# A change to a kernel

A Trainium2 kernel in Tile. Each change is traced through the code before it is run; then its result is given, and at the end why.

## The inputs

From the reference program:

~~~python
D_MODEL = 1024
BATCH = 1
SEQ = 512
DEPTH = 1
D_MIX = D_MODEL
ATT_HEADS = 8
ATT_KV_HEADS = 2
ATT_HEAD_DIM = 64
WINDOW = 128
ATT_BLOCK = 128
GLA_HEADS = 4
GLA_DK = 64
GLA_DV = 128
GLA_GATE_RANK = 16
GLA_TAU = 16.0
GLA_CHUNK = 64
PEER_HEADS = 8
PEER_QDIM = 256
N_KEYS = 128
N_EXPERTS = N_KEYS * N_KEYS
PEER_TOPK = 16
PEER_BLOCK = 128
NORM_EPS = 1e-6
ATT_Q_W = ATT_HEADS * ATT_HEAD_DIM
ATT_KV_W = ATT_KV_HEADS * ATT_HEAD_DIM
GLA_QK_W = GLA_HEADS * GLA_DK
GLA_V_W = GLA_HEADS * GLA_DV
IN_SIZES = (ATT_Q_W, ATT_KV_W, ATT_KV_W, GLA_QK_W, GLA_QK_W, GLA_V_W, GLA_V_W, GLA_GATE_RANK)
IN_WIDTH = sum(IN_SIZES)
kernel_name = "hymba_swa_sink_gla_peer_adaln"
_drawn_inputs = setup_inputs
def setup_inputs(seed: int = 0) -> dict:
    key = jax.random.key(seed)
    ks = jax.random.split(key, 20)
    f32 = jnp.float32
    nrm = lambda k, shape, s: jax.random.normal(k, shape, f32) * s
    L = DEPTH
    return {
        "x": nrm(ks[0], (BATCH, SEQ, D_MODEL), 1.0),
        "c": nrm(ks[1], (BATCH, D_MODEL), 1.0),
        "w_ada": nrm(ks[2], (L, D_MODEL, 6 * D_MODEL), 0.5 * D_MODEL ** -0.5),
        "b_ada": nrm(ks[3], (L, 6 * D_MODEL), 0.02),
        "norm1_w": 1.0 + nrm(ks[4], (L, D_MODEL), 0.02),
        "w_in": nrm(ks[5], (L, D_MODEL, IN_WIDTH), D_MODEL ** -0.5),
        "attn_sinks": nrm(ks[6], (L, ATT_HEADS), 0.5),
        "gla_gate_up": nrm(ks[7], (L, GLA_GATE_RANK, GLA_QK_W), GLA_GATE_RANK ** -0.5),
        "gla_gate_bias": nrm(ks[8], (L, GLA_QK_W), 0.1),
        "gla_norm_w": 1.0 + nrm(ks[9], (L, GLA_DV), 0.02),
        "w_out": nrm(ks[10], (L, D_MIX, D_MODEL), D_MIX ** -0.5),
        "norm2_w": 1.0 + nrm(ks[11], (L, D_MODEL), 0.02),
        "peer_wq": nrm(ks[12], (L, D_MODEL, PEER_HEADS * PEER_QDIM), D_MODEL ** -0.5),
        "peer_subkeys": nrm(ks[13], (L, PEER_HEADS, 2, N_KEYS, PEER_QDIM // 2), (PEER_QDIM // 2) ** -0.5),
        "peer_u": nrm(ks[14], (L, N_EXPERTS, D_MODEL), D_MODEL ** -0.5),
        "peer_v": nrm(ks[15], (L, N_EXPERTS, D_MODEL), (PEER_HEADS * PEER_TOPK) ** -0.5),
        "final_norm_w": 1.0 + nrm(ks[16], (D_MODEL,), 0.02),
    }
def setup_inputs(seed=0):
    import zlib
    import numpy as np
    out = dict(_drawn_inputs(seed))
    spreads = {}
    factors = {'b_ada': 3.9,
     'norm1_w': 8.0,
     'attn_sinks': 180.879,
     'gla_gate_bias': 8.0,
     'gla_norm_w': 8.0,
     'norm2_w': 8.0,
     'peer_wq': 3.964,
     'peer_subkeys': 3.954,
     'peer_u': 4.394,
     'peer_v': 3.926,
     'final_norm_w': 24.939}
    for name, (base, spread) in spreads.items():
        noise = np.random.default_rng([zlib.crc32(name.encode()), seed]).standard_normal(out[name].shape)
        drawn = base * np.exp(spread * noise) if base else spread * noise
        out[name] = __import__('jax').numpy.asarray(drawn.astype(out[name].dtype))
    for name, factor in factors.items():
        out[name] = (out[name] * factor).astype(out[name].dtype)
    return out
~~~

## The kernel

This version passes the check below.

~~~python
from contextlib import ExitStack
import concourse.bass as bass
import concourse.tile as tile
from concourse import mybir
from concourse._compat import with_exitstack
F32 = mybir.dt.float32
FR = mybir.dt.float32r
BF = mybir.dt.bfloat16
I32 = mybir.dt.int32
U32 = mybir.dt.uint32
AF = mybir.ActivationFunctionType
OP = mybir.AluOpType
AX = mybir.AxisListType
PSUM = bass.MemoryType.PSUM
P = 128
D = 1024
KD = 8
NT = 4
T = 512
EPS = 1e-6
NEG = -1.0e30
FMIN = -3.4028234663852886e38
TAU = 16.0
NL = 7
DENSE = (0, 1, 2)
TD = 128 * len(DENSE)
GB = 3
TG = 16
NGRP = TD // TG
@with_exitstack
def peer_block_kernel(ctx: ExitStack, tc: tile.TileContext, a: dict, out: bass.AP, dbg=None):
    nc = tc.nc
    dbg = dbg or {}
    def dump(name, t):
        if name in dbg:
            nc.sync.dma_start(dbg[name], t)
    cp = ctx.enter_context(tc.tile_pool(name="cp", bufs=1, side="left"))
    st = ctx.enter_context(tc.tile_pool(name="st", bufs=1, side="left"))
    dr = ctx.enter_context(tc.tile_pool(name="dr", bufs=1, space=bass.MemoryType.DRAM))
    ps = ctx.enter_context(tc.tile_pool(name="ps", bufs=2, space=PSUM, side="left"))
    nc.scalar.preload_act_table_set("natural_log_exp_and_others")
    ring = {}
    def raw(shape, name):
        return st.tile(shape, F32, tag="raw", bufs=3, name=name)
    def hilo(src, shape, name, lo_eng):
        pool, bufs = ring["hl"]
        hi = pool.tile(shape, FR, tag="hi", bufs=bufs, name=name + "h")
        lo = pool.tile(shape, FR, tag="lo", bufs=bufs, name=name + "l")
        nc.scalar.activation(hi, src, AF.Copy)
        lo_eng.tensor_tensor(lo, src, hi, OP.subtract)
        return hi, lo
    def mm3(acc, lh, ll, rh, rl, start, stop):
        nc.tensor.matmul(acc, lh, rh, start=start, stop=False)
        nc.tensor.matmul(acc, lh, rl, start=False, stop=False)
        nc.tensor.matmul(acc, ll, rh, start=False, stop=stop)
    def bcast_load(t, src, n):
        nc.sync.dma_start(t, bass.AP(tensor=src.tensor, offset=src.offset, ap=[[0, P], [1, n]]))
    def rstd_of(pool, ss, n, w, name):
        m = pool.tile([P, w], F32, name=name + "m", tag="rsm", bufs=2)
        y = pool.tile([P, w], F32, name=name + "y", tag="rsy", bufs=2)
        t = pool.tile([P, w], F32, name=name + "t", tag="rst", bufs=2)
        nc.vector.tensor_scalar(m, ss, 1.0 / n, EPS, op0=OP.mult, op1=OP.add)
        nc.scalar.activation(y, m, AF.Ln)
        nc.scalar.activation(y, y, AF.Exp, scale=-0.5)
        nc.vector.tensor_tensor(t, y, y, OP.mult)
        nc.vector.tensor_tensor(t, t, m, OP.mult)
        nc.vector.tensor_scalar(t, t, -0.5, 1.5, op0=OP.mult, op1=OP.add)
        nc.vector.tensor_tensor(y, y, t, OP.mult)
        return y
    cT = cp.tile([P, KD], F32, name="cT")
    nc.sync.dma_start(cT, a["cT"])
    vec = cp.tile([P, 48 + 8 + 8 + 2], F32, name="vec")
    nc.sync.dma_start(vec, a["vecT"])
    badaT, n1T, n2T, gbT = vec[:, 0:48], vec[:, 48:56], vec[:, 56:64], vec[:, 64:66]
    xin = []
    for q in range(2):
        xr = raw([P, 2, D], f"xr{q}")
        nc.sync.dma_start(xr, a["x"][q * 256:(q + 1) * 256, :].rearrange("(n p) d -> p n d", p=P))
        xin += [xr[:, 0, :], xr[:, 1, :]]
    iop = cp.tile([P, P], I32, name="iop")
    nc.gpsimd.iota(iop, pattern=[[1, P]], base=0, channel_multiplier=-1)
    ident = cp.tile([P, P], F32, name="ident")
    nc.vector.tensor_scalar(ident, iop, 0.0, None, op0=OP.is_equal)
    ion = cp.tile([P, P], F32, name="ion")
    nc.gpsimd.iota(ion, pattern=[[1, P]], base=0, channel_multiplier=0, allow_small_or_imprecise_dtypes=True)
    iob = cp.tile([P, 16], BF, name="iob")
    nc.vector.tensor_copy(iob, ion[:, :16])
    ones = cp.tile([P, P], F32, name="ones")
    nc.vector.memset(ones, 1.0)
    sink = cp.tile([P, 8], F32, name="sink")
    gnw = cp.tile([P, P], F32, name="gnw")
    modT = cp.tile([P, 48], F32, name="modT")
    if dbg:
        nc.vector.memset(modT, 0.0)
    gate1b = cp.tile([P, D], F32, name="gate1b")
    gate2b = cp.tile([P, D], F32, name="gate2b")
    aT = cp.tile([P, 2, KD], F32, name="aT")
    scs = cp.tile([P, KD], F32, name="scs")
    x1d = dr.tile([NT, P, D], F32, name="x1d")
    fps = ExitStack()
    psf = fps.enter_context(tc.tile_pool(name="psf", bufs=6, space=PSUM, side="right"))
    def bank(name):
        return psf.tile([P, 512], F32, tag="b", name=name)
    frG_s, frT_s, frA_s = ExitStack(), ExitStack(), ExitStack()
    frG = frG_s.enter_context(tc.tile_pool(name="frG", bufs=1, side="right"))
    frT = frT_s.enter_context(tc.tile_pool(name="frT", bufs=1, side="right"))
    frA = frA_s.enter_context(tc.tile_pool(name="frA", bufs=1, side="right"))
    ring["hl"] = (frA, 3)
    qT = frT.tile([P, 4, T], F32, name="qT")
    kT = frT.tile([P, T], F32, name="kT")
    vN = frT.tile([P, NT, P], F32, name="vN")
    gqT = frG.tile([P, 2, T], F32, name="gqT")
    gkT = frG.tile([P, 2, T], F32, name="gkT")
    laT = frG.tile([P, 2, T], F32, name="laT")
    gv = frG.tile([P, NT, 512], F32, name="gv")
    gg = frG.tile([P, NT, 512], F32, name="gg")
    glrT = frG.tile([16, T], F32, name="glrT")
    gup = frG.tile([16, 256], F32, name="gup")
    nc.scalar.activation(scs, cT, AF.Exp, scale=-1.0)
    nc.vector.tensor_scalar(scs, scs, 1.0, None, op0=OP.add)
    nc.vector.reciprocal(scs, scs)
    nc.vector.tensor_tensor(scs, scs, cT, OP.mult)
    def mod_part(v):
        acc = frA.tile([P, D], F32, tag="m4", bufs=2, name=f"macc{v}")
        for k2 in range(0, KD, 2):
            w = raw([P, 2, D], f"wa{v}_{k2}")
            nc.sync.dma_start(w, a["w_ada"][k2 * P:(k2 + 2) * P, v * D:(v + 1) * D].rearrange("(k p) d -> p k d", p=P))
            for i in range(2):
                k = k2 + i
                if k == 0:
                    nc.vector.tensor_scalar(acc, w[:, i, :], scs[:, 0:1], None, op0=OP.mult)
                else:
                    nc.vector.scalar_tensor_tensor(acc, w[:, i, :], scs[:, k:k + 1], acc, op0=OP.mult, op1=OP.add)
        if v in (2, 5):
            dst = gate1b if v == 2 else gate2b
            for q in range(2):
                qs = slice(q * 512, (q + 1) * 512)
                pb = bank(f"gb{v}{q}")
                nc.tensor.matmul(pb, ones, acc[:, qs], start=True, stop=True)
                nc.vector.tensor_tensor(dst[:, qs], dst[:, qs], pb, OP.add)
        else:
            pb = bank(f"mt{v}")
            for i in range(KD):
                nc.tensor.matmul(pb[:, i:i + 1], acc[:, i * P:(i + 1) * P], ones[:, 0:1], start=True, stop=True)
            nc.vector.tensor_tensor(modT[:, v * 8:v * 8 + 8], pb[:, 0:8], badaT[:, v * 8:v * 8 + 8], OP.add)
            if v in (1, 4):
                nc.vector.scalar_tensor_tensor(aT[:, v // 3, :], modT[:, v * 8:v * 8 + 8], 1.0,
                                               n1T if v == 1 else n2T, op0=OP.add, op1=OP.mult)
    def norm_stats(src, n, pool, tag, bufs, name):
        sq = pool.tile([P, D], F32, tag=tag, bufs=bufs, name=f"sq{name}{n}")
        ss = pool.tile([P, 1], F32, tag="ss", bufs=2, name=f"ss{name}{n}")
        nc.scalar.activation(sq, src, AF.Square, accum_out=ss)
        return rstd_of(pool, ss, float(D), 1, f"r{name}{n}")
    xn = [(gv if n < 2 else gg).rearrange("p a b -> p (a b)")[:, (n % 2) * D:(n % 2 + 1) * D] for n in range(NT)]
    for n in range(NT):
        r = norm_stats(xin[n], n, frA, "m4", 2, "a")
        nc.vector.tensor_scalar(xn[n], xin[n], r, None, op0=OP.mult)
    mod_part(0)
    mod_part(1)
    bcast_load(sink, a["sinks"], 8)
    bcast_load(gnw, a["gnw"], P)
    nc.sync.dma_start(gup, a["gup"])
    hTh = frA.tile([P, KD, T], FR, name="hTh")
    hTl = frA.tile([P, KD, T], FR, name="hTl")
    for k in range(KD):
        pt = bank(f"xt{k}")
        for n in range(NT):
            nc.tensor.transpose(pt[:, n * P:(n + 1) * P], xn[n][:, k * P:(k + 1) * P], ident)
        h32 = frA.tile([P, T], F32, tag="h32", bufs=2, name=f"h32_{k}")
        nc.scalar.activation(h32, pt, AF.Identity, bias=modT[:, k:k + 1], scale=aT[:, 0, k:k + 1])
        nc.scalar.activation(hTh[:, k, :], h32, AF.Copy)
        nc.vector.tensor_tensor(hTl[:, k, :], h32, hTh[:, k, :], OP.subtract)
        if "hT" in dbg:
            nc.sync.dma_start(dbg["hT"][k], h32)
    def load_group(src, g, w, name, engs):
        r = raw([P, KD, w], f"{name}{g}")
        nc.sync.dma_start(r, src)
        parts = []
        for s in range(2):
            parts.append(hilo(r[:, 4 * s:4 * s + 4, :], [P, 4, w], f"{name}{g}_{s}", engs[s]))
        return lambda k: (parts[k // 4][0][:, k % 4, :], parts[k // 4][1][:, k % 4, :])
    IN_ENG = (nc.vector, nc.gpsimd)
    def proj_T(g, dests):
        w = load_group(a["w_in"][g], g, 256, "wi", IN_ENG)
        for s in range(2):
            pt = bank(f"pj{g}{s}")
            for k in range(KD):
                h, l = w(k)
                mm3(pt, h[:, s * P:(s + 1) * P], l[:, s * P:(s + 1) * P], hTh[:, k, :], hTl[:, k, :],
                    k == 0, k == KD - 1)
            nc.scalar.activation(dests[s], pt, AF.Copy)
    def proj_N(g, dst, col):
        w = load_group(a["w_in"][g], g, 256, "wi", IN_ENG)
        for n in range(0, NT, 2):
            pt = bank(f"pn{g}{n}").rearrange("p (a b) -> p a b", a=2)
            for s in range(2):
                for k in range(KD):
                    h, l = w(k)
                    mm3(pt[:, s, :], hTh[:, k, (n + s) * P:(n + s + 1) * P], hTl[:, k, (n + s) * P:(n + s + 1) * P],
                        h, l, k == 0, k == KD - 1)
            nc.scalar.activation(dst[:, n:n + 2, col:col + 256], pt, AF.Copy)
    proj_T(0, (qT[:, 0, :], qT[:, 1, :]))
    proj_T(1, (qT[:, 2, :], qT[:, 3, :]))
    vT = frA.tile([P, T], F32, tag="h32", bufs=2, name="vT")
    proj_T(2, (kT, vT))
    pv = bank("pv")
    for n in range(NT):
        nc.tensor.transpose(pv[:, n * P:(n + 1) * P], vT[:, n * P:(n + 1) * P], ident)
    nc.scalar.activation(vN.rearrange("p a b -> p (a b)"), pv, AF.Copy)
    am = frT.tile([P, 256], F32, name="am")
    nc.vector.memset(am, 0.0)
    nc.gpsimd.affine_select(am[:, :P], am[:, :P], pattern=[[1, P]], compare_op=OP.is_gt, fill=NEG,
                            base=0, channel_multiplier=-1)
    nc.gpsimd.affine_select(am[:, P:], am[:, P:], pattern=[[-1, P]], compare_op=OP.is_ge, fill=NEG,
                            base=0, channel_multiplier=1)
    mixA = [frG.tile([P, 4, P], F32, name=f"mixA{n}") for n in range(NT)]
    def attention(n):
        W = P if n == 0 else 256
        nh = W // P
        k0 = max(n - 1, 0) * P
        mask = am[:, 256 - W:]
        po = bank(f"po{n}")
        for jj in range(2):
            sS = frT.tile([P, 4, W], F32, tag="sS", bufs=2, name=f"sS{n}{jj}")
            hs = slice(4 * jj, 4 * jj + 4)
            for j in range(2):
                for s in range(2):
                    pa = bank(f"sc{n}{jj}{j}{s}")
                    r = slice(s * 64, s * 64 + 64)
                    nc.tensor.matmul(pa[:, :W], qT[r, 2 * jj + j, n * P:(n + 1) * P], kT[r, k0:k0 + W],
                                     start=True, stop=True)
                    nc.vector.scalar_tensor_tensor(sS[:, 2 * j + s, :], pa[:, :W], 0.125, mask,
                                                   op0=OP.mult, op1=OP.add)
            mx = frT.tile([P, 4], F32, tag="mx", bufs=2, name=f"mx{n}{jj}")
            nmx = frT.tile([P, 4], F32, tag="nmx", bufs=2, name=f"nmx{n}{jj}")
            Z = frT.tile([P, 4], F32, tag="Z", bufs=2, name=f"Z{n}{jj}")
            es = frT.tile([P, 4], F32, tag="es", bufs=2, name=f"es{n}{jj}")
            nc.vector.tensor_reduce(mx, sS, axis=AX.X, op=OP.max)
            nc.vector.tensor_tensor(mx, mx, sink[:, hs], OP.max)
            nc.vector.tensor_scalar(nmx, mx, -1.0, None, op0=OP.mult)
            for h in range(4):
                nc.scalar.activation(sS[:, h, :], sS[:, h, :], AF.Exp, bias=nmx[:, h:h + 1], accum_out=Z[:, h:h + 1])
            nc.vector.tensor_tensor(es, sink[:, hs], mx, OP.subtract)
            nc.scalar.activation(es, es, AF.Exp)
            nc.vector.tensor_tensor(Z, Z, es, OP.add)
            nc.vector.reciprocal(Z, Z)
            for h in range(4):
                nc.vector.tensor_scalar(sS[:, h, :], sS[:, h, :], Z[:, h:h + 1], None, op0=OP.mult)
            per = 4 // nh
            for hp in range(0, 4, per):
                PT = frT.tile([P, per, nh, P], F32, tag="PT", bufs=2, name=f"PT{n}{jj}{hp}")
                pt = bank(f"pt{n}{jj}{hp}").rearrange("p (a b c) -> p a b c", a=per, b=nh)
                for i in range(per):
                    for b in range(nh):
                        nc.tensor.transpose(pt[:, i, b, :], sS[:, hp + i, b * P:(b + 1) * P], ident)
                nc.scalar.activation(PT, pt, AF.Copy)
                for i in range(per):
                    j, s = divmod(hp + i, 2)
                    for b in range(nh):
                        nc.tensor.matmul(po[s * 64:s * 64 + 64, (2 * jj + j) * P:(2 * jj + j + 1) * P],
                                         vN[:, n - nh + 1 + b, s * 64:s * 64 + 64], PT[:, i, b, :],
                                         start=(b == 0), stop=(b == nh - 1))
        nc.scalar.activation(mixA[n].rearrange("p a b -> p (a b)"), po, AF.Copy)
    for n in range(NT):
        attention(n)
    wg = raw([P, KD, 16], "wglr")
    nc.sync.dma_start(wg, a["w_glr"])
    wgh, wgl = hilo(wg, [P, KD, 16], "wglr", nc.vector)
    pg = bank("pglr")
    for k in range(KD):
        mm3(pg[:16, :], wgh[:, k, :], wgl[:, k, :], hTh[:, k, :], hTl[:, k, :], k == 0, k == KD - 1)
    nc.scalar.activation(glrT, pg[:16, :], AF.Copy)
    for j in range(2):
        pz = bank(f"pz{j}")
        nc.tensor.matmul(pz, gup[:, j * P:(j + 1) * P], glrT, start=True, stop=True)
        z = laT[:, j, :]
        e = frA.tile([P, T], F32, tag="h32", bufs=2, name=f"e{j}")
        nc.scalar.activation(z, pz, AF.Identity, bias=gbT[:, j:j + 1])
        nc.scalar.activation(e, z, AF.Abs)
        nc.scalar.activation(e, e, AF.Exp, scale=-1.0)
        nc.scalar.activation(e, e, AF.Ln, bias=1.0)
        nc.vector.scalar_tensor_tensor(z, z, 0.0, e, op0=OP.min, op1=OP.subtract)
        nc.vector.tensor_scalar(z, z, 1.0 / TAU, None, op0=OP.mult)
    proj_T(3, (gqT[:, 0, :], gqT[:, 1, :]))
    proj_T(4, (gkT[:, 0, :], gkT[:, 1, :]))
    lm = frG.tile([P, NL + 1, P], F32, name="lm")
    ia = frA.tile([P, P], I32, tag="h32", bufs=2, name="ia")
    ib = frA.tile([P, P], I32, tag="h32", bufs=2, name="ib")
    nc.gpsimd.iota(ia, pattern=[[1, P]], base=0, channel_multiplier=0)
    nc.gpsimd.iota(ib, pattern=[[0, P]], base=0, channel_multiplier=1)
    xf = frG.tile([P, P], F32, name="xf")
    nc.vector.tensor_tensor(ia, ia, ib, OP.bitwise_xor)
    nc.vector.tensor_copy(xf, ia)
    nc.vector.tensor_scalar(lm[:, NL, :], iop, 0.0, None, op0=OP.is_gt)
    nc.vector.tensor_tensor(xf, xf, lm[:, NL, :], OP.mult)
    for L in range(NL):
        m = 64 >> L
        nc.vector.tensor_scalar(lm[:, L, :], xf, float(m), None, op0=OP.is_ge)
        nc.vector.scalar_tensor_tensor(lm[:, L, :], xf, float(2 * m), lm[:, L, :], op0=OP.is_lt, op1=OP.mult)
    nc.vector.tensor_copy(lm[:, NL, :], ident)
    sm = frG.tile([P, 256], F32, name="sm")
    nc.vector.memset(sm, 1.0)
    nc.vector.memset(sm.rearrange("p (a b) -> p a b", a=2)[:, :, 0:1], 0.0)
    S = [frG.tile([P, 2, P], F32, name=f"S{j}") for j in range(2)]
    for j in range(2):
        nc.gpsimd.memset(S[j], 0.0)
    def gla_prep(n):
        tsl = slice(n * P, (n + 1) * P)
        b = frG.tile([P, 256], F32, tag="b", bufs=1, name=f"b{n}")
        q = frG.tile([P, 256], F32, tag="q", bufs=1, name=f"q{n}")
        k = frG.tile([P, 256], F32, tag="k", bufs=1, name=f"k{n}")
        v2 = lambda t: t.rearrange("p (j t) -> p j t", j=2)
        nc.vector.tensor_copy(v2(b), laT[:, :, tsl])
        nc.vector.tensor_tensor_scan(b, sm, b, 0.0, op0=OP.mult, op1=OP.add)
        nc.vector.tensor_scalar(v2(q), gqT[:, :, tsl], 0.125, None, op0=OP.mult)
        nc.vector.tensor_copy(v2(k), gkT[:, :, tsl])
        E = frG.tile([P, NL + 2, 256], F32, tag="E", bufs=1, name=f"E{n}")
        half = lambda t, m: t.rearrange("p (g w) -> p g w", w=2 * m)
        for L in range(NL):
            m = 64 >> L
            bv, ev = half(b, m), half(E[:, L, :], m)
            ref = bv[:, :, m - 1:m].to_broadcast([P, 128 // m, m])
            nc.vector.tensor_tensor(ev[:, :, :m], ref, bv[:, :, :m], OP.subtract)
            nc.vector.tensor_tensor(ev[:, :, m:], bv[:, :, m:], ref, OP.subtract)
        nc.vector.tensor_tensor(v2(E[:, NL, :]), v2(b)[:, :, P - 1:P].to_broadcast([P, 2, P]), v2(b), OP.subtract)
        nc.vector.tensor_copy(E[:, NL + 1, :], b)
        nc.scalar.activation(E, E, AF.Exp)
        for L in range(NL):
            m = 64 >> L
            ev = half(E[:, L, :], m)
            nc.gpsimd.tensor_tensor(ev[:, :, m:], ev[:, :, m:], half(q, m)[:, :, m:], OP.mult)
            nc.gpsimd.tensor_tensor(ev[:, :, :m], ev[:, :, :m], half(k, m)[:, :, :m], OP.mult)
        kl = frG.tile([P, 256], F32, tag="kl", bufs=1, name=f"kl{n}")
        qe = frG.tile([P, 256], F32, tag="qe", bufs=1, name=f"qe{n}")
        el = frG.tile([P, 2], F32, tag="el", bufs=2, name=f"el{n}")
        nc.vector.tensor_tensor(kl, E[:, NL, :], k, OP.mult)
        nc.vector.tensor_tensor(qe, E[:, NL + 1, :], q, OP.mult)
        nc.vector.tensor_copy(el, v2(E[:, NL + 1, :])[:, :, P - 1])
        return q, k, E, kl, qe, el
    def gla_scores(n, q, k, E):
        at = []
        for h in range(4):
            j, s = divmod(h, 2)
            r = slice(s * 64, s * 64 + 64)
            cs = slice(j * P, (j + 1) * P)
            MM = frG.tile([P, NL + 1, P], F32, tag="MM", bufs=1, name=f"MM{n}{h}")
            for half in range(2):
                pa = bank(f"pa{n}{h}{half}").rearrange("p (a b) -> p a b", a=4)
                for i in range(4):
                    L = 4 * half + i
                    if L < NL:
                        nc.tensor.matmul(pa[:, i, :], E[r, L, cs], E[r, L, cs], start=True, stop=True)
                    else:
                        nc.tensor.matmul(pa[:, i, :], k[r, cs], q[r, cs], start=True, stop=True)
                nc.vector.tensor_tensor(MM[:, 4 * half:4 * half + 4, :], pa, lm[:, 4 * half:4 * half + 4, :], OP.mult)
            t = frG.tile([P, P], F32, tag="at", bufs=5, name=f"at{n}{h}")
            nc.vector.tensor_reduce(t, MM.rearrange("p l t -> p t l"), axis=AX.X, op=OP.add)
            at.append(t)
        return at
    def gla_out(n, at, kl, qe, el, mixG):
        go = bank(f"go{n}")
        for h in range(4):
            j, s = divmod(h, 2)
            gsl = slice(h * P, (h + 1) * P)
            if n > 0:
                nc.tensor.matmul(go[:, gsl], qe[:, j * P:(j + 1) * P], S[j][:, s, :], start=True, stop=False)
            nc.tensor.matmul(go[:, gsl], at[h], gv[:, n, gsl], start=(n == 0), stop=True)
        if n < NT - 1:
            pk = bank(f"pk{n}")
            for j in range(2):
                nc.tensor.transpose(pk[:, j * P:(j + 1) * P], kl[:, j * P:(j + 1) * P], ident)
            kn = frG.tile([P, 256], F32, tag="kn", bufs=1, name=f"kn{n}")
            nc.scalar.activation(kn, pk[:, :256], AF.Copy)
            pS = bank(f"pS{n}")
            for h in range(4):
                j, s = divmod(h, 2)
                nc.tensor.matmul(pS[s * 64:s * 64 + 64, j * P:(j + 1) * P], kn[:, h * 64:(h + 1) * 64],
                                 gv[:, n, h * P:(h + 1) * P], start=True, stop=True)
            for h in range(4):
                j, s = divmod(h, 2)
                r = slice(s * 64, s * 64 + 64)
                nc.vector.scalar_tensor_tensor(S[j][r, s, :], S[j][r, s, :], el[r, j:j + 1],
                                               pS[r, j * P:(j + 1) * P], op0=OP.mult, op1=OP.add)
        gs = frG.tile([P, 512], F32, tag="gs", bufs=1, name=f"gs{n}")
        sq = frG.tile([P, P], F32, tag="gsq", bufs=1, name=f"gsq{n}")
        ss = frG.tile([P, 4], F32, tag="gss", bufs=2, name=f"gss{n}")
        for h in range(4):
            nc.scalar.activation(sq, go[:, h * P:(h + 1) * P], AF.Square, accum_out=ss[:, h:h + 1])
        r4 = rstd_of(frG, ss, float(P), 4, f"gr{n}")
        for h in range(4):
            gsl = slice(h * P, (h + 1) * P)
            nc.vector.scalar_tensor_tensor(gs[:, gsl], go[:, gsl], r4[:, h:h + 1], gg[:, n, gsl],
                                           op0=OP.mult, op1=OP.mult)
        pt = bank(f"gt{n}")
        for h in range(4):
            nc.tensor.transpose(pt[:, h * P:(h + 1) * P], gs[:, h * P:(h + 1) * P], ident)
        nc.scalar.activation(mixG.rearrange("p a b -> p (a b)"), pt, AF.Copy)
    prep = {0: gla_prep(0)}
    ats = {0: gla_scores(0, *prep[0][:3])}
    proj_N(5, gv, 0)
    proj_N(6, gv, 256)
    proj_N(7, gg, 0)
    proj_N(8, gg, 256)
    bcast_load(gate1b, a["b_ada"][0:1, 2 * D:3 * D], D)
    bcast_load(gate2b, a["b_ada"][0:1, 5 * D:6 * D], D)
    for v in (2, 3, 4, 5):
        mod_part(v)
    dump("modT", modT)
    dump("gate1b", gate1b)
    dump("laT", laT)
    dump("qT", qT)
    dump("gv", gv)
    ggf = gg.rearrange("p a b -> p (a b)")
    nc.scalar.activation(ggf, ggf, AF.Silu)
    gg3 = ggf.rearrange("p (a b) -> p a b", b=P)
    nc.gpsimd.tensor_tensor(gg3, gg3, gnw[:, None, :].to_broadcast([P, 16, P]), OP.mult)
    frA_s.close()
    frT_s.close()
    frW_s = ExitStack()
    frW = frW_s.enter_context(tc.tile_pool(name="frW", bufs=1, side="right", reuse_waits="tile"))
    wo = frW.tile([P, KD, D], F32, name="wo")
    for q in range(4):
        nc.sync.dma_start(wo[:, 2 * q:2 * q + 2, :], a["w_out"][:, 2 * q:2 * q + 2, :])
    h2p = ctx.enter_context(tc.tile_pool(name="h2p", bufs=1, side="left", reuse_waits="tile"))
    h2Th = h2p.tile([P, KD, T], FR, name="h2Th")
    h2Tl = h2p.tile([P, KD, T], FR, name="h2Tl")
    h2n = h2p.tile([P, D], F32, name="h2n")
    ix_u = h2p.tile([P, P], I32, name="ix_u")
    ix_v = h2p.tile([P, P], I32, name="ix_v")
    gg_g = h2p.tile([P, P], F32, name="gg_g")
    for n in range(NT):
        if n > 0:
            prep[n] = gla_prep(n)
            ats[n] = gla_scores(n, *prep[n][:3])
        mixG = frG.tile([P, 4, P], F32, tag="mixG", bufs=2, name=f"mixG{n}")
        gla_out(n, ats[n], *prep[n][3:], mixG)
        if "mixT" in dbg:
            nc.sync.dma_start(dbg["mixT"][n][:, 0:4], mixA[n])
            nc.sync.dma_start(dbg["mixT"][n][:, 4:8], mixG)
        x1 = frW.tile([P, D], F32, tag="x1", bufs=2, name=f"x1_{n}")
        nc.sync.dma_start(x1, a["x"][n * P:(n + 1) * P, :])
        for q in range(2):
            qs = slice(q * 512, (q + 1) * 512)
            pw = bank(f"pw{n}{q}")
            for k in range(KD):
                lh = mixA[n][:, k, :] if k < 4 else mixG[:, k - 4, :]
                nc.tensor.matmul(pw, lh, wo[:, k, qs], start=(k == 0), stop=(k == KD - 1))
            mg = frW.tile([P, 512], F32, tag="mg", bufs=2, name=f"mg{n}{q}")
            nc.vector.tensor_tensor(mg, pw, gate1b[:, qs], OP.mult)
            nc.gpsimd.tensor_tensor(x1[:, qs], x1[:, qs], mg, OP.add)
        nc.sync.dma_start(x1d[n], x1)
        if "x1" in dbg:
            nc.sync.dma_start(dbg["x1"][n], x1)
        r = norm_stats(x1, n, frW, "xn2", 1, "b")
        xn2 = frW.tile([P, D], F32, tag="xn2", bufs=1, name=f"xn2_{n}")
        nc.vector.tensor_scalar(xn2, x1, r, None, op0=OP.mult)
        h32 = frW.tile([P, KD, P], F32, tag="h2_32", bufs=1, name=f"h2_{n}")
        for half in range(2):
            pt = bank(f"x2t{n}{half}").rearrange("p (a b) -> p a b", a=4)
            for i in range(4):
                k = 4 * half + i
                nc.tensor.transpose(pt[:, i, :], xn2[:, k * P:(k + 1) * P], ident)
            for i in range(4):
                k = 4 * half + i
                nc.scalar.activation(h32[:, k, :], pt[:, i, :], AF.Identity, bias=modT[:, 24 + k:25 + k],
                                     scale=aT[:, 1, k:k + 1])
        nc.scalar.activation(h2Th[:, :, n * P:(n + 1) * P], h32, AF.Copy)
        nc.vector.tensor_tensor(h2Tl[:, :, n * P:(n + 1) * P], h32, h2Th[:, :, n * P:(n + 1) * P], OP.subtract)
        if n == GB:
            for half in range(2):
                pb = bank(f"h2n{half}")
                for i in range(4):
                    nc.tensor.transpose(pb[:, i * P:(i + 1) * P], h32[:, 4 * half + i, :], ident)
                nc.scalar.activation(h2n[:, half * 512:(half + 1) * 512], pb, AF.Copy)
        if "h2T" in dbg:
            nc.sync.dma_start(dbg["h2T"][n], h32)
    frW_s.close()
    frG_s.close()
    hl = ctx.enter_context(tc.tile_pool(name="hl", bufs=1, side="left", reuse_waits="tile"))
    ring["hl"] = (hl, 4)
    dnA = ctx.enter_context(tc.tile_pool(name="dnA", bufs=1, side="left", reuse_waits="tile"))
    rt_s = ExitStack()
    rt = rt_s.enter_context(tc.tile_pool(name="rt", bufs=1, side="right", reuse_waits="tile"))
    sk = rt.tile([P, 16, P], F32, name="sk")
    nc.sync.dma_start(sk, a["skT"])
    TV = [rt.tile([P, 16, 16], F32, name=f"TV{n}") for n in range(NT)]
    TI = [rt.tile([P, 16, 16], U32, name=f"TI{n}") for n in range(NT)]
    for h in range(8):
        w = load_group(a["wq"][h], h, 256, "wq", (nc.gpsimd, nc.gpsimd))
        qh = rt.tile([P, 2, T], F32, tag="qh", bufs=2, name=f"qh{h}")
        for s in range(2):
            pt = bank(f"pq{h}{s}")
            for k in range(KD):
                hh, ll = w(k)
                mm3(pt, hh[:, s * P:(s + 1) * P], ll[:, s * P:(s + 1) * P], h2Th[:, k, :], h2Tl[:, k, :],
                    k == 0, k == KD - 1)
            nc.scalar.activation(qh[:, s, :], pt, AF.Copy)
        for n in range(0, NT, 2):
            pt = bank(f"pss{h}{n}").rearrange("p (a b c) -> p a b c", a=2, b=2)
            for i in range(2):
                for s in range(2):
                    nc.tensor.matmul(pt[:, i, s, :], qh[:, s, (n + i) * P:(n + i + 1) * P], sk[:, 2 * h + s, :],
                                     start=True, stop=True)
            sc = rt.tile([P, 2, 2, P], F32, tag="sc", bufs=3, name=f"sc{h}{n}")
            nc.scalar.activation(sc, pt, AF.Copy)
            if "ss" in dbg:
                for i in range(2):
                    nc.sync.dma_start(dbg["ss"][n + i, :, 2 * h:2 * h + 2, :], sc[:, i])
            for i in range(2):
                for s in range(2):
                    v = TV[n + i][:, 2 * h + s, :]
                    ix = TI[n + i][:, 2 * h + s, :]
                    src = sc[:, i, s, :]
                    sc2 = rt.tile([P, P], F32, tag="sc2", bufs=2, name=f"sd{h}{n}{i}{s}")
                    nc.vector.max(v[:, 0:8], src)
                    nc.vector.max_index(ix[:, 0:8], v[:, 0:8], src)
                    nc.vector.match_replace(sc2, v[:, 0:8], src, FMIN)
                    nc.vector.max(v[:, 8:16], sc2)
                    nc.vector.max_index(ix[:, 8:16], v[:, 8:16], sc2)
    gates = {}
    I1 = {}
    I2 = {}
    def route(n):
        tv = TV[n].rearrange("p (h s) k -> p h s k", s=2)
        ca = rt.tile([P, 8, 80], F32, tag="ca", bufs=1, name=f"ca{n}")
        cb = rt.tile([P, 80], F32, tag="cb", bufs=2, name=f"cb{n}")
        nc.vector.tensor_tensor(ca[:, :, 0:16], tv[:, :, 0, 0:1].to_broadcast([P, 8, 16]), tv[:, :, 1, :], OP.add)
        nc.vector.tensor_tensor(ca[:, :, 72:80], tv[:, :, 0, 8:16], tv[:, :, 1, 0:1].to_broadcast([P, 8, 8]), OP.add)
        for r in range(1, 8):
            nc.vector.tensor_tensor(ca[:, :, 8 + 8 * r:16 + 8 * r], tv[:, :, 0, r:r + 1].to_broadcast([P, 8, 8]),
                                    tv[:, :, 1, 0:8], OP.add)
        bv = rt.tile([P, 8, 16], F32, tag="bv", bufs=1, name=f"bv{n}")
        bp = rt.tile([P, 8, 16], U32, tag="bp", bufs=1, name=f"bp{n}")
        for h in range(8):
            cb = rt.tile([P, 80], F32, tag="cb", bufs=2, name=f"cb{n}{h}")
            nc.vector.max(bv[:, h, 0:8], ca[:, h, :])
            nc.vector.max_index(bp[:, h, 0:8], bv[:, h, 0:8], ca[:, h, :])
            nc.vector.match_replace(cb, bv[:, h, 0:8], ca[:, h, :], FMIN)
            nc.vector.max(bv[:, h, 8:16], cb)
            nc.vector.max_index(bp[:, h, 8:16], bv[:, h, 8:16], cb)
        g = rt.tile([P, P], F32, tag="g", bufs=2, name=f"g{n}")
        g3 = g.rearrange("p (h k) -> p h k", h=8)
        zz = rt.tile([P, 8], F32, tag="zz", bufs=2, name=f"zz{n}")
        nc.vector.tensor_tensor(g3, bv, bv[:, :, 0:1].to_broadcast([P, 8, 16]), OP.subtract)
        nc.scalar.activation(g, g, AF.Exp)
        nc.vector.tensor_reduce(zz, g3, axis=AX.X, op=OP.add)
        nc.vector.reciprocal(zz, zz)
        nc.vector.tensor_tensor(g3, g3, zz[:, :, None].to_broadcast([P, 8, 16]), OP.mult)
        pf = rt.tile([P, P], F32, tag="pf", bufs=1, name=f"pf{n}")
        pr = rt.tile([P, P], U32, tag="pr", bufs=1, name=f"pr{n}")
        rf = rt.tile([P, P], F32, tag="rf", bufs=1, name=f"rf{n}")
        k1 = rt.tile([P, P], F32, tag="k1", bufs=1, name=f"k1{n}")
        k1b = rt.tile([P, P], BF, tag="k1b", bufs=1, name=f"k1b{n}")
        k2 = rt.tile([P, P], F32, tag="k2", bufs=1, name=f"k2{n}")
        k2b = rt.tile([P, P], BF, tag="k2b", bufs=1, name=f"k2b{n}")
        bpf = bp.rearrange("p h k -> p (h k)")
        nc.vector.tensor_copy(pf, bpf)
        nc.vector.tensor_scalar(pr, bpf, 3, None, op0=OP.logical_shift_right)
        nc.vector.tensor_copy(rf, pr)
        nc.vector.tensor_scalar(k1, rf, -1.0, 0.0, op0=OP.add, op1=OP.max)
        nc.vector.tensor_scalar(k2, pf, -72.0, 0.0, op0=OP.add, op1=OP.max)
        nc.vector.tensor_tensor(k1b, k1, k2, OP.add)
        nc.vector.scalar_tensor_tensor(k2, rf, -8.0, pf, op0=OP.mult, op1=OP.add)
        nc.vector.tensor_scalar(rf, rf, 1.0, 8.0, op0=OP.is_equal, op1=OP.mult)
        nc.vector.tensor_tensor(k2, k2, rf, OP.add)
        nc.vector.scalar_tensor_tensor(k2b, pf, 72.0, k2, op0=OP.is_lt, op1=OP.mult)
        tib = rt.tile([P, 8, 2, 16], BF, tag="tib", bufs=1, name=f"tib{n}")
        nc.vector.tensor_copy(tib.rearrange("p h s k -> p (h s k)"), TI[n].rearrange("p a k -> p (a k)"))
        for s, kb, store in ((0, k1b, I1), (1, k2b, I2)):
            oh = rt.tile([P, 8, 16, 16], BF, tag="oh", bufs=1, name=f"oh{n}{s}")
            kb4 = kb.rearrange("p (h k) -> p h k", h=8)[:, :, :, None].to_broadcast([P, 8, 16, 16])
            nc.vector.tensor_tensor(oh.rearrange("p h k c -> p (h k) c"),
                                    kb[:, :, None].to_broadcast([P, P, 16]),
                                    iob[:, None, :].to_broadcast([P, P, 16]), OP.is_equal)
            nc.vector.tensor_tensor(oh, oh, tib[:, :, s, None, :].to_broadcast([P, 8, 16, 16]), OP.mult)
            res = rt.tile([P, P], F32, tag=f"I{s}", bufs=2, name=f"I{s}_{n}")
            nc.vector.tensor_reduce(res, oh.rearrange("p h k c -> p (h k) c"), axis=AX.X, op=OP.add)
            store[n] = res
        gates[n] = g
        if "I1" in dbg:
            nc.sync.dma_start(dbg["I1"][n], I1[n])
            nc.sync.dma_start(dbg["I2"][n], I2[n])
            nc.sync.dma_start(dbg["g"][n], g)
    Gd = dr.tile([NGRP, P, P, TG], F32, name="Gd")
    def gate_matrix(bi, n):
        tr = []
        for nm, src in (("i1", I1[n]), ("i2", I2[n]), ("g", gates[n])):
            pt = bank(f"tr{nm}{n}")
            nc.tensor.transpose(pt[:, :P], src, ident)
            t = rt.tile([P, P], F32, tag="tr" + nm, bufs=2, name=f"tr{nm}{n}")
            nc.scalar.activation(t, pt[:, :P], AF.Copy)
            tr.append(t)
        i1t, i2t, gt = tr
        for q in range(P // TG):
            gs = rt.tile([P, P, TG], F32, tag="gs", bufs=2, name=f"gs{n}{q}")
            for f in range(TG // 4):
                pt = bank(f"pg{n}{q}{f}").rearrange("p (a b) -> p a b", a=4)
                for i in range(4):
                    t = q * TG + f * 4 + i
                    o1 = rt.tile([P, P], F32, tag="o1", bufs=3, name=f"o1_{n}{t}")
                    o2 = rt.tile([P, P], F32, tag="o2", bufs=3, name=f"o2_{n}{t}")
                    nc.vector.tensor_scalar(o1, ion, i1t[:, t:t + 1], None, op0=OP.is_equal)
                    nc.vector.tensor_scalar(o2, ion, i2t[:, t:t + 1], gt[:, t:t + 1], op0=OP.is_equal, op1=OP.mult)
                    nc.tensor.matmul(pt[:, i, :], o1, o2, start=True, stop=True)
                nc.scalar.activation(gs[:, :, 4 * f:4 * f + 4].rearrange("p b a -> p a b"), pt, AF.Copy)
            nc.sync.dma_start(Gd[bi * (P // TG) + q], gs)
    for bi, n in enumerate(DENSE):
        route(n)
        gate_matrix(bi, n)
    route(GB)
    nc.vector.scalar_tensor_tensor(ix_u, I1[GB], 128.0, I2[GB], op0=OP.mult, op1=OP.add)
    nc.vector.scalar_tensor_tensor(ix_v, I2[GB], 128.0, I1[GB], op0=OP.mult, op1=OP.add)
    nc.vector.tensor_copy(gg_g, gates[GB])
    rt_s.close()
    fps.close()
    dn = ctx.enter_context(tc.tile_pool(name="dn", bufs=1, side="right", reuse_waits="tile"))
    pacc = ctx.enter_context(tc.tile_pool(name="pacc", bufs=1, space=PSUM, side="right", reuse_waits="tile"))
    acc = [pacc.tile([P, 512], F32, name=f"acc{i}") for i in range(2 * len(DENSE))]
    fwb = dn.tile([P, D], F32, name="fwb")
    bcast_load(fwb, a["fw"], D)
    gacc = dn.tile([P, D], F32, name="gacc")
    hid = dn.tile([P, P], F32, name="hid")
    hg = dn.tile([P, P], F32, name="hg")
    NS = P
    VLAG = 16
    def gather_u(s):
        ur = dn.tile([P, D], F32, tag="gr", bufs=4, name=f"gu{s}")
        nc.gpsimd.indirect_dma_start(out=ur, out_offset=None, in_=a["u"],
                                     in_offset=bass.IndirectOffsetOnAxis(ap=ix_u[:, s:s + 1], axis=0))
        nc.vector.scalar_tensor_tensor(ur, ur, 1.0, h2n, op0=OP.mult, op1=OP.mult, accum_out=hid[:, s:s + 1])
        if s % 8 == 7:
            sl = slice(s - 7, s + 1)
            nc.scalar.activation(hg[:, sl], hid[:, sl], AF.Gelu)
            nc.vector.tensor_tensor(hg[:, sl], hg[:, sl], gg_g[:, sl], OP.mult)
    def gather_v(s):
        vr = dn.tile([P, D], F32, tag="gr", bufs=4, name=f"gv{s}")
        nc.gpsimd.indirect_dma_start(out=vr, out_offset=None, in_=a["vP"],
                                     in_offset=bass.IndirectOffsetOnAxis(ap=ix_v[:, s:s + 1], axis=0))
        if s == 0:
            nc.vector.tensor_scalar(gacc, vr, hg[:, 0:1], None, op0=OP.mult)
        else:
            nc.vector.scalar_tensor_tensor(gacc, vr, hg[:, s:s + 1], gacc, op0=OP.mult, op1=OP.add)
    vPc = a["vP"].rearrange("(c i) d -> c i d", i=P)
    us = vs = 0
    gring = None
    LAG = 12
    ges = {}
    def u_part(c):
        if c % 2 == 0:
            u_part.raw = raw([P, 2, KD, P], f"u{c}")
            nc.sync.dma_start(u_part.raw, a["uT"][c // 2])
        uh, ul = hilo(u_part.raw[:, c % 2], [P, KD, P], f"uc{c}", nc.vector)
        ph = ps.tile([P, TD], F32, tag="ph", name=f"ph{c}")
        for k in range(KD):
            mm3(ph, uh[:, k, :], ul[:, k, :], h2Th[:, k, :TD], h2Tl[:, k, :TD], k == 0, k == KD - 1)
        ges[c] = dnA.tile([P, NGRP, TG], F32, tag="ge", bufs=LAG + 2, name=f"ge{c}")
        nc.scalar.activation(ges[c].rearrange("p g t -> p (g t)"), ph, AF.Gelu)
    def v_part(c):
        if c % 2 == 0:
            v_part.raw = raw([P, 2, D], f"v{c}")
            nc.sync.dma_start(v_part.raw, vPc[c:c + 2].rearrange("c i d -> i c d"))
        if c % 8 == 0:
            v_part.g = dn.tile([P, NGRP, 8, TG], F32, tag="gring", bufs=2, name=f"gr{c}")
            nc.sync.dma_start(v_part.g, Gd[:, :, c:c + 8, :].rearrange("g p c t -> p g c t"))
        vh, vl = hilo(v_part.raw[:, c % 2], [P, D], f"vc{c}", nc.vector)
        ge = ges.pop(c)
        nc.vector.tensor_tensor(ge, ge, v_part.g[:, :, c % 8, :], OP.mult)
        gef = ge.rearrange("p g t -> p (g t)")
        Ah = dnA.tile([P, TD], FR, tag="Ah", bufs=2, name=f"Ah{c}")
        Al = dnA.tile([P, TD], FR, tag="Al", bufs=2, name=f"Al{c}")
        nc.scalar.activation(Ah, gef, AF.Copy)
        nc.vector.tensor_tensor(Al, gef, Ah, OP.subtract)
        for i in range(len(DENSE)):
            for q in range(2):
                mm3(acc[2 * i + q], Ah[:, i * P:(i + 1) * P], Al[:, i * P:(i + 1) * P],
                    vh[:, q * 512:(q + 1) * 512], vl[:, q * 512:(q + 1) * 512], c == 0, c == P - 1)
    for c in range(P + LAG):
        if c < P:
            u_part(c)
        if c >= LAG:
            v_part(c - LAG)
        f = max(c - LAG, 0) * (NS + VLAG) / (P - 4)
        while us < min(NS, f):
            gather_u(us)
            us += 1
        while vs < min(NS, f - VLAG):
            gather_v(vs)
            vs += 1
    def finish(n, srcs):
        y = dn.tile([P, D], F32, tag="gr", bufs=4, name=f"y{n}")
        for q in range(2):
            qs = slice(q * 512, (q + 1) * 512)
            nc.vector.tensor_tensor(y[:, qs], srcs[q], gate2b[:, qs], OP.mult)
        xr = dn.tile([P, D], F32, tag="gr", bufs=4, name=f"xf{n}")
        nc.sync.dma_start(xr, x1d[n])
        nc.vector.tensor_tensor(y, y, xr, OP.add)
        sq = dn.tile([P, D], F32, tag="gr", bufs=4, name=f"sqf{n}")
        ss = dn.tile([P, 1], F32, tag="ss", bufs=2, name=f"ssf{n}")
        nc.scalar.activation(sq, y, AF.Square, accum_out=ss)
        r = rstd_of(dn, ss, float(D), 1, f"rf{n}")
        nc.vector.scalar_tensor_tensor(y, y, r, fwb, op0=OP.mult, op1=OP.mult)
        nc.sync.dma_start(out[n * P:(n + 1) * P, :], y)
    finish(GB, [gacc[:, 0:512], gacc[:, 512:1024]])
    for i, n in enumerate(DENSE):
        finish(n, [acc[2 * i], acc[2 * i + 1]])
def layouts(inp):
    import numpy as np
    g = {k: np.asarray(v) for k, v in inp.items()}
    o = {}
    c = np.ascontiguousarray
    o["x"] = c(g["x"].reshape(T, D))
    o["cT"] = c(g["c"].reshape(KD, P).T)
    o["w_ada"] = c(g["w_ada"][0])
    o["b_ada"] = c(g["b_ada"])
    t = lambda v: v.reshape(-1, P).T
    o["vecT"] = c(np.concatenate([t(g["b_ada"][0]), t(g["norm1_w"][0]), t(g["norm2_w"][0]),
                                  t(g["gla_gate_bias"][0])], axis=1))
    o["sinks"] = c(g["attn_sinks"].reshape(2, 4).T.reshape(1, 8))
    o["gnw"] = c(g["gla_norm_w"])
    o["fw"] = c(g["final_norm_w"].reshape(1, D))
    w = g["w_in"][0].reshape(KD, P, -1)
    heads = np.arange(512).reshape(8, 64)
    perm = np.concatenate([np.concatenate([heads[j], heads[j + 4]]) for j in range(4)])
    ar = np.arange
    cols = np.concatenate([perm, ar(512, 640), ar(640, 768), ar(768, 1024), ar(1024, 1280), ar(1280, 1792),
                           ar(1792, 2304)])
    o["w_in"] = c(w[:, :, cols].reshape(KD, P, 9, 256).transpose(2, 1, 0, 3))
    o["w_glr"] = c(w[:, :, 2304:2320].transpose(1, 0, 2))
    o["gup"] = c(g["gla_gate_up"][0])
    rows = np.concatenate([perm, ar(512, 1024)])
    o["w_out"] = c(g["w_out"][0][rows].reshape(KD, P, D).transpose(1, 0, 2))
    o["wq"] = c(g["peer_wq"][0].reshape(KD, P, 8, 256).transpose(2, 1, 0, 3))
    o["skT"] = c(g["peer_subkeys"][0].reshape(16, P, P).transpose(2, 0, 1))
    u = g["peer_u"][0]
    o["u"] = c(u)
    o["uT"] = c(u.reshape(P, 64, 2, KD, P).transpose(1, 4, 2, 3, 0))
    o["vP"] = c(g["peer_v"][0].reshape(P, P, D).transpose(1, 0, 2).reshape(P * P, D))
    return o
_OUT = (T, D)
def kernel(**inputs):
    import numpy as _np
    import concourse.bacc as _bacc
    import concourse.tile as _tile
    from concourse import mybir as _mybir
    from concourse.bass_utils import run_bass_kernel_spmd as _run
    nc = _bacc.Bacc("TRN2", target_bir_lowering=False, num_devices=1)
    arrays, aps = {}, {}
    for name, arr in layouts(inputs).items():
        arrays[f"in_{name}_dram"] = arr
        aps[name] = nc.dram_tensor(f"in_{name}_dram", arr.shape, _mybir.dt.from_np(arr.dtype),
                                   kind="ExternalInput").ap()
    o = nc.dram_tensor("out_0_dram", _OUT, F32, kind="ExternalOutput").ap()
    with _tile.TileContext(nc) as tc:
        peer_block_kernel(tc, aps, o)
    r = _run(nc, [arrays], core_ids=[0])
    return _np.asarray(r.results[0]["out_0_dram"]).reshape(1, T, D)
~~~

## The check

Each version is built for the chip and then run in the instruction-level simulator with its race detector on. The run must end, and the outputs must be finite and agree with the reference within bounds. A version can fail by a data race, a semaphore race, a deadlock, NaN or inf, wrong values, a read of memory that it has not written, or a refusal by the build. The simulator fills memory that was never written with NaN and refuses most reads of bytes that still belong to an earlier tile. Tile gives a tile its slot at its first write; tiles of one tag take their slots in the order in which the code first writes them, while other ready work may be reordered; a deadlock over slots is found when the kernel is built.

## Change 1, to the kernel above

~~~diff
--- before.py
+++ after.py
@@ -101,6 +101,8 @@
     psf = fps.enter_context(tc.tile_pool(name="psf", bufs=6, space=PSUM, side="right"))
     def bank(name):
         return psf.tile([P, 512], F32, tag="b", name=name)
+    def pbank(name):
+        return ps.tile([P, 512], F32, tag="ph", name=name)
     frG_s, frT_s, frA_s = ExitStack(), ExitStack(), ExitStack()
     frG = frG_s.enter_context(tc.tile_pool(name="frG", bufs=1, side="right"))
     frT = frT_s.enter_context(tc.tile_pool(name="frT", bufs=1, side="right"))
@@ -120,8 +122,8 @@
     nc.vector.tensor_scalar(scs, scs, 1.0, None, op0=OP.add)
     nc.vector.reciprocal(scs, scs)
     nc.vector.tensor_tensor(scs, scs, cT, OP.mult)
-    def mod_part(v):
-        acc = frA.tile([P, D], F32, tag="m4", bufs=2, name=f"macc{v}")
+    def mod_part(v, pool, tag):
+        acc = pool.tile([P, D], F32, tag=tag, bufs=2, name=f"macc{v}")
         for k2 in range(0, KD, 2):
             w = raw([P, 2, D], f"wa{v}_{k2}")
             nc.sync.dma_start(w, a["w_ada"][k2 * P:(k2 + 2) * P, v * D:(v + 1) * D].rearrange("(k p) d -> p k d", p=P))
@@ -155,8 +157,8 @@
     for n in range(NT):
         r = norm_stats(xin[n], n, frA, "m4", 2, "a")
         nc.vector.tensor_scalar(xn[n], xin[n], r, None, op0=OP.mult)
-    mod_part(0)
-    mod_part(1)
+    mod_part(0, frA, "m4")
+    mod_part(1, frA, "m4")
     bcast_load(sink, a["sinks"], 8)
     bcast_load(gnw, a["gnw"], P)
     nc.sync.dma_start(gup, a["gup"])
@@ -183,7 +185,7 @@
     def proj_T(g, dests):
         w = load_group(a["w_in"][g], g, 256, "wi", IN_ENG)
         for s in range(2):
-            pt = bank(f"pj{g}{s}")
+            pt = pbank(f"pj{g}{s}")
             for k in range(KD):
                 h, l = w(k)
                 mm3(pt, h[:, s * P:(s + 1) * P], l[:, s * P:(s + 1) * P], hTh[:, k, :], hTl[:, k, :],
@@ -192,7 +194,7 @@
     def proj_N(g, dst, col):
         w = load_group(a["w_in"][g], g, 256, "wi", IN_ENG)
         for n in range(0, NT, 2):
-            pt = bank(f"pn{g}{n}").rearrange("p (a b) -> p a b", a=2)
+            pt = pbank(f"pn{g}{n}").rearrange("p (a b) -> p a b", a=2)
             for s in range(2):
                 for k in range(KD):
                     h, l = w(k)
@@ -263,10 +265,12 @@
         nc.scalar.activation(mixA[n].rearrange("p a b -> p (a b)"), po, AF.Copy)
     for n in range(NT):
         attention(n)
+    bcast_load(gate1b, a["b_ada"][0:1, 2 * D:3 * D], D)
+    mod_part(2, frA, "m4")
     wg = raw([P, KD, 16], "wglr")
     nc.sync.dma_start(wg, a["w_glr"])
     wgh, wgl = hilo(wg, [P, KD, 16], "wglr", nc.vector)
-    pg = bank("pglr")
+    pg = pbank("pglr")
     for k in range(KD):
         mm3(pg[:16, :], wgh[:, k, :], wgl[:, k, :], hTh[:, k, :], hTl[:, k, :], k == 0, k == KD - 1)
     nc.scalar.activation(glrT, pg[:16, :], AF.Copy)
@@ -401,10 +405,6 @@
     proj_N(6, gv, 256)
     proj_N(7, gg, 0)
     proj_N(8, gg, 256)
-    bcast_load(gate1b, a["b_ada"][0:1, 2 * D:3 * D], D)
-    bcast_load(gate2b, a["b_ada"][0:1, 5 * D:6 * D], D)
-    for v in (2, 3, 4, 5):
-        mod_part(v)
     dump("modT", modT)
     dump("gate1b", gate1b)
     dump("laT", laT)
@@ -412,6 +412,7 @@
     dump("gv", gv)
     ggf = gg.rearrange("p a b -> p (a b)")
     nc.scalar.activation(ggf, ggf, AF.Silu)
+    tc.keep_in_program_order(nc.scalar.preload_act_table_set("natural_log_exp_and_others"))
     gg3 = ggf.rearrange("p (a b) -> p a b", b=P)
     nc.gpsimd.tensor_tensor(gg3, gg3, gnw[:, None, :].to_broadcast([P, 16, P]), OP.mult)
     frA_s.close()
@@ -428,6 +429,7 @@
     ix_u = h2p.tile([P, P], I32, name="ix_u")
     ix_v = h2p.tile([P, P], I32, name="ix_v")
     gg_g = h2p.tile([P, P], F32, name="gg_g")
+    bcast_load(gate2b, a["b_ada"][0:1, 5 * D:6 * D], D)
     for n in range(NT):
         if n > 0:
             prep[n] = gla_prep(n)
@@ -437,6 +439,8 @@
         if "mixT" in dbg:
             nc.sync.dma_start(dbg["mixT"][n][:, 0:4], mixA[n])
             nc.sync.dma_start(dbg["mixT"][n][:, 4:8], mixG)
+        if n < 3:
+            mod_part(3 + n, frW, "xn2")
         x1 = frW.tile([P, D], F32, tag="x1", bufs=2, name=f"x1_{n}")
         nc.sync.dma_start(x1, a["x"][n * P:(n + 1) * P, :])
         for q in range(2):
@@ -451,8 +455,8 @@
         nc.sync.dma_start(x1d[n], x1)
         if "x1" in dbg:
             nc.sync.dma_start(dbg["x1"][n], x1)
-        r = norm_stats(x1, n, frW, "xn2", 1, "b")
-        xn2 = frW.tile([P, D], F32, tag="xn2", bufs=1, name=f"xn2_{n}")
+        r = norm_stats(x1, n, frW, "xn2", 2, "b")
+        xn2 = frW.tile([P, D], F32, tag="xn2", bufs=2, name=f"xn2_{n}")
         nc.vector.tensor_scalar(xn2, x1, r, None, op0=OP.mult)
         h32 = frW.tile([P, KD, P], F32, tag="h2_32", bufs=1, name=f"h2_{n}")
         for half in range(2):
@@ -489,7 +493,7 @@
         w = load_group(a["wq"][h], h, 256, "wq", (nc.gpsimd, nc.gpsimd))
         qh = rt.tile([P, 2, T], F32, tag="qh", bufs=2, name=f"qh{h}")
         for s in range(2):
-            pt = bank(f"pq{h}{s}")
+            pt = pbank(f"pq{h}{s}")
             for k in range(KD):
                 hh, ll = w(k)
                 mm3(pt, hh[:, s * P:(s + 1) * P], ll[:, s * P:(s + 1) * P], h2Th[:, k, :], h2Tl[:, k, :],
@@ -595,13 +599,20 @@
             gs = rt.tile([P, P, TG], F32, tag="gs", bufs=2, name=f"gs{n}{q}")
             for f in range(TG // 4):
                 pt = bank(f"pg{n}{q}{f}").rearrange("p (a b) -> p a b", a=4)
+                o1 = rt.tile([P, 4, P], F32, tag="o1", bufs=3, name=f"o1_{n}{q}{f}")
+                t0 = q * TG + f * 4
+                if f % 2 == 0:
+                    for i in range(4):
+                        nc.scalar.activation(o1[:, i, :], ion, AF.Abs, bias=i1t[:, t0 + i:t0 + i + 1], scale=-1.0)
+                    nc.scalar.activation(o1, o1, AF.Relu, bias=1.0, scale=-1.0)
+                else:
+                    for i in range(4):
+                        nc.gpsimd.tensor_scalar(o1[:, i, :], ion, i1t[:, t0 + i:t0 + i + 1], None, op0=OP.is_equal)
                 for i in range(4):
-                    t = q * TG + f * 4 + i
-                    o1 = rt.tile([P, P], F32, tag="o1", bufs=3, name=f"o1_{n}{t}")
-                    o2 = rt.tile([P, P], F32, tag="o2", bufs=3, name=f"o2_{n}{t}")
-                    nc.vector.tensor_scalar(o1, ion, i1t[:, t:t + 1], None, op0=OP.is_equal)
+                    t = t0 + i
+                    o2 = rt.tile([P, P], F32, tag="o2", bufs=6, name=f"o2_{n}{t}")
                     nc.vector.tensor_scalar(o2, ion, i2t[:, t:t + 1], gt[:, t:t + 1], op0=OP.is_equal, op1=OP.mult)
-                    nc.tensor.matmul(pt[:, i, :], o1, o2, start=True, stop=True)
+                    nc.tensor.matmul(pt[:, i, :], o1[:, i, :], o2, start=True, stop=True)
                 nc.scalar.activation(gs[:, :, 4 * f:4 * f + 4].rearrange("p b a -> p a b"), pt, AF.Copy)
             nc.sync.dma_start(Gd[bi * (P // TG) + q], gs)
     for bi, n in enumerate(DENSE):
@@ -649,15 +660,15 @@
         if c % 2 == 0:
             u_part.raw = raw([P, 2, KD, P], f"u{c}")
             nc.sync.dma_start(u_part.raw, a["uT"][c // 2])
-        uh, ul = hilo(u_part.raw[:, c % 2], [P, KD, P], f"uc{c}", nc.vector)
-        ph = ps.tile([P, TD], F32, tag="ph", name=f"ph{c}")
+        uh, ul = hilo(u_part.raw[:, c % 2], [P, KD, P], f"uc{c}", nc.gpsimd)
+        ph = ps.tile([P, 512], F32, tag="ph", name=f"ph{c}")[:, :TD]
         for k in range(KD):
             mm3(ph, uh[:, k, :], ul[:, k, :], h2Th[:, k, :TD], h2Tl[:, k, :TD], k == 0, k == KD - 1)
         ges[c] = dnA.tile([P, NGRP, TG], F32, tag="ge", bufs=LAG + 2, name=f"ge{c}")
         nc.scalar.activation(ges[c].rearrange("p g t -> p (g t)"), ph, AF.Gelu)
     def v_part(c):
         if c % 2 == 0:
-            v_part.raw = raw([P, 2, D], f"v{c}")
+            v_part.raw = dn.tile([P, 2, D], F32, tag="vraw", bufs=2, name=f"v{c}")
             nc.sync.dma_start(v_part.raw, vPc[c:c + 2].rearrange("c i d -> i c d"))
         if c % 8 == 0:
             v_part.g = dn.tile([P, NGRP, 8, TG], F32, tag="gring", bufs=2, name=f"gr{c}")
@@ -674,6 +685,7 @@
             for q in range(2):
                 mm3(acc[2 * i + q], Ah[:, i * P:(i + 1) * P], Al[:, i * P:(i + 1) * P],
                     vh[:, q * 512:(q + 1) * 512], vl[:, q * 512:(q + 1) * 512], c == 0, c == P - 1)
+    ctx.enter_context(tc.manual_schedule(engines={mybir.EngineType.Pool}))
     for c in range(P + LAG):
         if c < P:
             u_part(c)
~~~

### Trace

1. Hunks in order.
 - `pbank` adds [P,512] F32 tiles under tag `ph` in pool `ps` (2 slots).
 - `mod_part(v, pool, tag)` takes its `acc` from a chosen pool with `bufs=2`; v = 0, 1 stay in frA `m4`.
 - `proj_T`, `proj_N`, `pglr` and `pq` move from `bank` to `pbank`.
 - `gate1b` load and `mod_part(2)` move to just after attention.
 - The old loop `for v in (2, 3, 4, 5)` and both gate loads leave their place before the dumps.
 - A second `preload_act_table_set` follows the Silu.
 - The `gate2b` load moves before the output loop; `mod_part(3 + n, frW, "xn2")` enters that loop for n < 3.
 - `xn2` goes to 2 slots.
 - `o1` becomes [P,4,P], built on ScalarE or GpSimd; `o2` gets 6 slots.
 - The u-side `lo` goes to GpSimd; `ph` is a [:, :TD] view of 512 columns; v rows go to `dn` tag `vraw`, 2 slots; Pool gets a manual schedule.

2. PSUM. `ph` is 512*4 = 2048 bytes, one bank, so 2 banks in `ps`. `psf` holds 6, later replaced by `pacc` with 3*2 = 6. The sum is 8 of 8. `pq`, `pj` and `pn` tiles are each evacuated by an activation Copy before the slot is needed two tiles later. The view `[:, :TD]` is 384 columns, inside one bank. No overflow.

3. `mod_part(2)`. It does `dst[:, qs] + pb` into `gate1b`; the line `bcast_load(gate1b, ...)` now precedes it, so `gate1b` has bytes before the add. frA is still open there, and `m4` has two slots. The first reader is `nc.vector.tensor_tensor(mg, pw, gate1b[:, qs], OP.mult)`, later in the code. Sound.

4. `mod_part` in the output loop, run by hand. Question: does each result exist before its first reader?
 - n = 0: v = 3. The else branch writes `modT[:, 24:32]`. `if v in (1, 4)` is false, so `aT` is not touched.
 - Still n = 0: `nc.scalar.activation(h32[:, k, :], pt[:, i, :], AF.Identity, bias=modT[:, 24 + k:25 + k], scale=aT[:, 1, k:k + 1])`. The bias is `modT[:, 24..31]`, written by v = 3. The scale is `aT[:, 1, 0..7]`.
 - n = 1: v = 4. It writes `modT[:, 32:40]`, then `aT[:, v // 3, :]`, with 4 // 3 = 1.
 - n = 2: v = 5 adds into `gate2b`, whose only reader is `finish`.
 - n = 3: no call.

5. Other writers of `aT[:, 1, :]` are sought. `aT = cp.tile([P, 2, KD], F32, name="aT")` has no memset. `mod_part(1, frA, "m4")` writes row 1 // 3 = 0 only. The memset under `if dbg:` covers `modT`, not `aT`, and `dbg` is empty in `kernel`. In the code before the change the loop over (2, 3, 4, 5) stood ahead of the output loop, so v = 4 came first. That order is gone.

6. Could reordering put the v = 4 write first? Dependencies follow the order in which the code issues accesses. The n = 0 scale reads are issued before the n = 1 write, so that write is held behind the reads as write-after-read. The n = 0 activations therefore meet bytes of `aT` that nothing has written, on every schedule. The tile itself has its slot, through the row-0 write, so nothing stops the read earlier. The 32 bytes hold the fill, NaN; `h32`, then `h2Th[:, :, 0:128]` and `h2Tl`, would carry it into routing for tokens 0 to 127. This is a finding.

7. Space, front loop, in bytes per partition. Left: cp 11,424, raw 3*8,192 = 24,576, h2p 38,400; sum 74,400. frG is about 76,608. frW: wo 32,768, x1 8,192, mg 4,096, xn2 2*4,096 = 8,192, h2_32 4,096, small tiles 256; sum 57,600. The total of 208,608 is under about 208 KiB, the figure the Trainium skill's SBUF page gives as usable.

8. Space, routing phase. Left grows by hl 8*4,096 = 32,768 and dnA 14*1,536 + 4*1,536 = 27,648, to 134,816. rt: sk 8,192; TV and TI 8,192; qh 8,192; sc 6,144; sc2 1,024; ca 2,560; cb 640; bv and bp 1,024; g 1,024; zz 64; five 512-byte fields 2,560; two bf16 fields 512; tib 512; oh 4,096; I0 and I1 2,048; tr 3,072; gs 16,384; o1 3*2,048 = 6,144; o2 6*512 = 3,072. That is 75,456, and 210,272 in all: it fits by about 2,500.

9. Space, dense phase. dn: fwb and gacc 8,192, hid and hg 1,024, gr 16,384, gring 24,576, vraw 16,384, small tiles about 256; 66,816. With 134,816 that is 201,632, which leaves room.

10. One-hot by ScalarE. `Abs` of i1 - ion, then `Relu(1 - |.|)`: for integers 0 to 127 this is 1 at equality and 0 elsewhere. The GpSimd form reads `ion` and `i1t`, both SBUF, and writes SBUF `o1`; no PSUM operand. Each `o1[:, i, :]` is written before its matmul. Values unchanged.

11. `xn2` ring, two slots, in the order macc, sq, xn2 per trip. At n = 0: macc3 and sq take the two slots, and xn2 takes one that is free again: macc3's after the matmuls that read it, or sq's, which frees after the Square. No holder waits on a later tile, so no cycle shows. The raw ring is likewise used in code order.

12. Pool order in the dense loop: u-side subtract, then the gathers of that trip. `lo_eng.tensor_tensor(lo, src, hi, OP.subtract)` has SBUF operands only, and the gathers wait on `ix_u`/`ix_v` and the `gr` slots, freed by VectorE work issued earlier. `vraw` is replaced every second c. What `manual_schedule` and `keep_in_program_order` do inside the builder is not printed; the verdict does not rest on them.

13. Weighing. The certain fault is at n = 0 of the output loop: the `scale=aT[:, 1, k:k + 1]` read precedes the only write of that row, one trip later. It comes before the routing and dense phases and does not depend on timing. NaN in later tensors would be its consequence, so the fault by its nature is a read of never-written memory. The forecast is a failure of that kind, with NaN as the alternative label.

Verdict before the run: it reads memory that it has not written, or goes out of bounds (chance of passing: 3 in 100).

### Result

The version read memory that it had not written, or went out of bounds.

~~~text
RuntimeError: Attempt to read data for sbuf tensor aT_90 (id: 20) accessed memory that's uninitialized
~~~

## Trying a fix

Steps 4 to 6 found this: `aT_90` is `aT`, whose row 1 the n = 0 activations read as `scale` before `mod_part(4, ...)` at n = 1 writes it. The schedule `3 + n` set it off; v = 3 and v = 4 must both precede the first `h32`.

~~~diff
--- before.py
+++ after.py
@@ -440,6 +440,6 @@
             nc.sync.dma_start(dbg["mixT"][n][:, 0:4], mixA[n])
             nc.sync.dma_start(dbg["mixT"][n][:, 4:8], mixG)
-        if n < 3:
-            mod_part(3 + n, frW, "xn2")
+        for v in ((3, 4), (5,), (), ())[n]:
+            mod_part(v, frW, "xn2")
         x1 = frW.tile([P, D], F32, tag="x1", bufs=2, name=f"x1_{n}")
         nc.sync.dma_start(x1, a["x"][n * P:(n + 1) * P, :])
~~~

Both `modT[:, 24:32]` and `aT[:, 1, :]` are now written before the n = 0 reads, while v = 5 still precedes `finish`. Tags and slot counts stay, so space does not grow. The ring `xn2` takes macc3, macc4, sq, xn2 in turn; each holder is released by earlier work, so no cycle shows. What remains is a fault hidden behind the first; a pass is the likelier outcome. Chance of passing: 87 in 100.

The patched version passed the check.

The run confirms that the row is written before it is read and that the slots, space and Pool order hold in the simulator; the patched version was not run on a chip. The patch cures the fault. It gives up the even spread of one call per trip: trip 0 now carries two and v = 5 moves up to n = 1. Calling `mod_part(4, frA, "m4")` beside `mod_part(2, frA, "m4")` is another place to mend, which was not run.

## Why change 1 failed

The deciding rule is in the check: a version can fail by a read of memory that it has not written, as it did here at an activation's `scale`, and for such a read a tile that has its slot through one row's write is no safer in its other rows. In the earlier kernel the loop `for v in (2, 3, 4, 5)` ahead of the output loop protected these reads.

On a chip (not run) the code would scale tokens 0 to 127 by leftover bytes in `aT`, so harm follows from the code's order.

The trace in hindsight. The forecast before the run was right, and for the true cause. Steps 4 to 6 decided it and hold. Recounted: 74,400, 76,608 and 57,600 give 208,608; the routing phase gives 75,456 and 210,272; the dense phase 66,816 and 201,632. Step 12 left `manual_schedule` and `keep_in_program_order` open as unprinted. The patched version keeps them and everything else outside the one hunk, so the check raised no objection to the `pbank` moves, the new `o1` build or the space totals.

To carry over. When a hoisted preparation loop is spread over the trips of a consumer loop, list for each trip what it reads and check that the call writing it comes before the read, in that trip, in an earlier one or ahead of the loop, row by row of a shared tile.
